# A change to a kernel

A Trainium2 kernel in raw Bass. Each change is traced through the code before it is run; then its result is given, and at the end why.

## The inputs

From the reference program:

~~~python
D_MODEL = 1024
BATCH = 1
SEQ = 512
DEPTH = 1
CHUNK = 64
N_META = 16
Q_BLOCK = 128
EPS = 1e-6
NEG_INF = -1e30
ROPE_BASE = 10000.0
FOX_HEADS = 8
FOX_HEAD_DIM = D_MODEL // (2 * FOX_HEADS)
FOX_WIDTH = FOX_HEADS * FOX_HEAD_DIM
MLA_HEADS = 8
MLA_NOPE_DIM = 64
MLA_ROPE_DIM = 32
MLA_V_DIM = D_MODEL // (2 * MLA_HEADS)
MLA_Q_RANK = D_MODEL // 4
MLA_KV_RANK = D_MODEL // 8
MLA_QK_DIM = MLA_NOPE_DIM + MLA_ROPE_DIM
MLA_WIDTH = MLA_HEADS * MLA_V_DIM
D_MIX = FOX_WIDTH + MLA_WIDTH
IN_SPLITS = (FOX_WIDTH, FOX_WIDTH, FOX_WIDTH, FOX_HEADS, FOX_WIDTH,
             MLA_Q_RANK, MLA_KV_RANK, MLA_ROPE_DIM, MLA_WIDTH)
D_IN = sum(IN_SPLITS)
CTX_LEN = 256
GRID_W = 64
D_MIX_2 = D_MODEL
HEAD_DIM = 64
ATT_HEADS = 8
ATT_KV_HEADS = 2
GQA_GROUP = ATT_HEADS // ATT_KV_HEADS
D_ATT = ATT_HEADS * HEAD_DIM
D_ATT_KV = ATT_KV_HEADS * HEAD_DIM
ATT_SCALE = HEAD_DIM ** -0.5
ROPE_THETA = 10000.0
ROPE_PAIRS = HEAD_DIM // 4
RWKV_HEADS = 8
RWKV_HEAD = 64
D_DECAY_LORA = 64
def setup_inputs(seed=0):
    out = dict(first_inputs(seed))
    for name, value in second_inputs(seed + 1).items():
        if name != "x":
            out[name + "_2"] = value
    return out
def setup_inputs(seed=0):
    import zlib
    import numpy as np
    out = dict(_drawn_inputs(seed))
    spreads = {}
    factors = {'q_norm': 4.3,
     'kv_norm': 2.828,
     'ctx_2': 4.161,
     'c_ctx_2': 3.316,
     'b_ada_2': 7.604,
     'q_gain_2': 8.0,
     'k_gain_2': 8.0,
     'decay_up_2': 8.0,
     'iclr_a0_2': 5.594,
     'iclr_up_2': 3.306,
     'k_k_2': 3.521,
     'k_a_2': 3.224,
     'lnx_g_2': 8.0,
     'lnx_b_2': 54.134,
     'ln1_b_2': 2.947,
     'ln2_b_2': 2.918}
    for name, (base, spread) in spreads.items():
        noise = np.random.default_rng([zlib.crc32(name.encode()), seed]).standard_normal(out[name].shape)
        drawn = base * np.exp(spread * noise) if base else spread * noise
        out[name] = __import__('jax').numpy.asarray(drawn.astype(out[name].dtype))
    for name, factor in factors.items():
        out[name] = (out[name] * factor).astype(out[name].dtype)
    return out
~~~

## The kernel

This version passes the check below. Parts that the changes do not touch are left out, as marked.

~~~python
from contextlib import ExitStack
import concourse.bass as bass
from concourse import mybir
F32 = mybir.dt.float32
U32 = mybir.dt.uint32
BF16 = mybir.dt.bfloat16
ALU = mybir.AluOpType
ACT = mybir.ActivationFunctionType
AX = mybir.AxisListType.X
P = 128
D = 1024
KT = D // P
# ... lines 13 to 19 left out
EXP, CAP = 16, 64
# ... lines 21 to 30 left out
for _name, _w in (("ident", 128), ("ident2", 64), ("causal", 128), ("mcos", 80), ("msin", 80),
# ... lines 32 to 45 left out
VEC = {}
# ... lines 47 to 52 left out
(LOAD, FIRST, PROJ1, FOX, MLAPREP, MLA, OUT1, MOD, PROJ2, QTURN, GQA, RWKV, RWPOST, OUT2, ROUTE, EXPERTS,
 FINAL) = range(17)
N_SCAN = 27
LIVES = [
    ("kept", KEPT, LOAD, FINAL), ("const", NCONST - KEPT, LOAD, RWPOST), ("vec", NVEC, LOAD, FINAL), ("small", 624, LOAD, FINAL),
# ... lines 58 to 70 left out
    ("mod", 96, LOAD, FINAL), ("csil", 16, LOAD, PROJ1), ("adarow", 4 * 512, LOAD, PROJ1), ("ctx", 2 * D, MLA, MOD), ("lnx", 6 * D, OUT1, MOD),
# ... lines 72 to 76 left out
    ("rT", 4 * SEQ, PROJ2, RWPOST), ("kT", 4 * TOK2, PROJ2, RWPOST), ("vT", 4 * TOK2, PROJ2, RWPOST),
    ("wal", TOK2, PROJ2, RWKV), ("gl", TOK2, PROJ2, RWPOST),
    ("mixT2", 4 * 512, GQA, OUT2),
    ("kkT", 4 * TOK2, PROJ2, RWKV), ("kksq", 4 * TOK2, PROJ2, PROJ2), ("kkn", TOK2, PROJ2, QTURN),
    ("lora", 2 * 512, GQA, RWKV), ("gateup", 512, GQA, RWPOST), ("scanc", NSCANC, GQA, RWKV),
    ("yacc", 4 * 512, RWKV, RWPOST), ("scan", N_SCAN * 512, RWKV, RWPOST), ("rwT", 4 * 512, RWKV, OUT2),
] + [
# ... lines 84 to 89 stand in the diff
    ("sg", 512 * 2, EXPERTS, EXPERTS), ("hidT", 2 * 512, EXPERTS, EXPERTS),
    ("ypair", 2 * D, EXPERTS, EXPERTS),
]
NHALF = 128 + 128 + 64
DMA_SCRATCH = 2048
MAXF = (229344 - DMA_SCRATCH - 128) // 4 - RING * SLOT - 64 - NHALF // 2
def place():
    def order(t):
        return t[0] != "xring", t[0] not in ("kept", "vec", "small", "mod"), first.index(t[0]) if t[0] in first else 99, -(t[3] - t[2]), -t[1]
# ... lines 99 to 147 left out
for _e in range(EXP + 1):
    EXP_ORDER += [("gu", _e, 0)] * (_e < EXP) + [("down", _e - 1, 0)] * (_e > 0) + [("gu", _e, 1)] * (_e < EXP)
# ... lines 150 to 159 left out
def unit_list(w):
    def cols(m, lo, n):
        return (m[:, lo:lo + n].rearrange("(k p) n -> p k n", p=P), m.shape[0] // P, n)
    def rows(m, half):
        return m.rearrange("(p k) n -> p k n", k=KT)[:, 4 * half:4 * half + 4, :], 4, D
# ... lines 165 to 177 left out
            units += [rows(w["exp_w_gate_2"][0, e], n), rows(w["exp_w_up_2"][0, e], n)]
        else:
            units += [rows(w["exp_w_down_2"][0, e], n) for n in range(2)]
    return units
STAGES = {
# ... lines 183 to 199 stand in the diff
        ("R1b", 0), ("an", 1), ("ab", 1), ("U0", 0), ("tX0", 1), ("Z1", 1), ("T", 0), ("x1", 1),
        ("rows", 1), ("U1", 0), ("Z2", 1), ("tX1", 1), ("dS1", 0), ("dS2", 0), ("x2", 1), ("lora", 2),
        ("Z3", 1), ("tX2", 1), ("y1", 0), ("x3", 1), ("ak", 1), ("tX3", 1), ("Z4", 1), ("y2", 0),
        ("vnT", 1), ("y3", 0), ("xt4", 1), ("R1a", 1),
    ),
# ... lines 205 to 219 left out
TILES = (1, 2, 0, 3)
# ... lines 221 to 245 left out
def program(nc, w, out):
    at, top = place()
    with ExitStack() as ctx:
# ... lines 249 to 256 left out
        def sem(name):
            if name not in sems:
                sems[name] = ctx.enter_context(nc.semaphore(name))
            return sems[name]
        def stage(name):
            return sem(next(k for k, v in STAGES.items() if name in v))
        def after(name):
            return stage(name), next(v.index(name) + 1 for v in STAGES.values() if name in v)
        def T(name, lo=0, n=None, p=(0, P)):
            off, size = at[name]
            assert lo + (size - lo if n is None else n) <= size, name
            return arena[p[0]:p[1], off + lo:off + (size if n is None else lo + n)]
# ... lines 269 to 279 left out
        def small(n):
            small_at[0] += n
            assert small_at[0] <= 624
            return T("small", small_at[0] - n, n)
        def bank(b, lo=0, n=BANK, p=(0, P)):
            return PS[p[0]:p[1], b * BANK + lo:b * BANK + lo + n]
        def bc(ap, n):
            return ap.unsqueeze(2).broadcast_to([ap.shape[0], ap.shape[1], n])
        def rep(ap, n):
            return ap.unsqueeze(1).broadcast_to([ap.shape[0], n, ap.shape[1]])
# ... lines 290 to 296 left out
        ln2 = ring[:, XSLOTS[(6 * EXP - 6) % XN], 0:2 * D]
# ... lines 298 to 303 left out
        bn_parts = small(12).rearrange("p (c n) -> p c n", n=6)
        bn_both = small(2)
        ln_var, ln_std, ln_rstd, ln_nb = (small(22) for _ in range(4))
        st_sum, st_nmean, st_ss, st_var, st_std, st_rstd, st_nb = (small(6) for _ in range(7))
        nbias, rsum, rinv = (small(32) for _ in range(3))
        gss, gstd, grs = small(44), small(44), small(44)
        mss, mstd, mrs = small(10), small(10), small(10)
        omsc = small(32)
        kah, kao = small(4), small(4)
# ... lines 313 to 318 stand in the diff
        phase_n = {}
        def phase_leave(e):
            e.drain()
            e.sem_inc(sem("phase_left"), 1)
            phase_n[e] = phase_n.get(e, 0) + 1
# ... lines 324 to 330 left out
            def link(ins):
                n[0] += 1
                ins.then_inc(sem(name), 1)
                e.wait_ge(sem(name), n[0])
                return ins
# ... lines 336 to 360 left out
        def _(sp):
            sp.dma_start(T("kept"), w["consts"][:, 0:KEPT]).then_inc(sem("ident_loaded"), 16)
            sp.dma_start(T("vec"), w["vecs"]).then_inc(sem("vec_loaded"), 16)
            xin = T("xin").rearrange("p (t d) -> p t d", d=D)
            sp.dma_start(xin[0:META, 4, :], w["meta"]).then_inc(sem("x_loaded4"), 16)
            sp.dma_start(xin[:, 0, :], w["x"][0, 0:P, :]).then_inc(sem("x_loaded0"), 16)
            for i, (src, k, n) in enumerate(units[:U_EXP]):
                if i == 1:
                    for t in range(1, 4):
                        sp.dma_start(xin[:, t, :], w["x"][0, t * P:(t + 1) * P, :]).then_inc(sem(f"x_loaded{t}"), 16)
                if i == RING:
                    sp.dma_start(T("const"), w["consts"][:, KEPT:NCONST]).then_inc(sem("const_loaded"), 16)
                if i >= RING:
                    sp.wait_ge(*last_read(i - RING))
                if i == UNIT_OF["cqkv"]:
                    sp.dma_start(unit(i)[:, :, 416:424], w["w_in"][0][:, 1536:1544].rearrange("(k p) n -> p k n", p=P))\
                        .then_inc(sem("flog_loaded"), 16)
                sp.dma_start(unit(i)[:, :, 0:416] if i == UNIT_OF["cqkv"] else unit(i), src).then_inc(loaded(i)[0], 16)
            for x, (src, _, _) in enumerate(units[U_EXP:]):
                slot = XSLOTS[x % XN]
                if x >= XN:
                    sp.wait_ge(*last_read(U_EXP + x - XN))
                elif slot == SCAN_SLOT:
                    for name, n in SCAN_TOTAL.items():
                        sp.wait_ge(sem(name), n)
                    sp.dma_start(T("x2"), x1_dram).then_inc(sem("x1_back"), 16)
# ... lines 387 to 392 stand in the diff
                elif slot < 8:
                    sp.wait_ge(sem("phase_left"), 4 * 7)
                elif slot == 8:
                    sp.wait_ge(sem("y_done"), 8)
                else:
                    for i, t in enumerate(TILES):
                        sp.wait_ge(sem("xn_ready"), i + 1)
                        sp.dma_start(xn_dram[t * P:(t + 1) * P, :], T("xn", t * D, D)).then_inc(sem("xn_saved"), 16)
                    sp.wait_ge(sem("phase_left"), 4 * 8)
                    sp.wait_ge(sem("rows_in"), 16)
                sp.dma_start(unit(U_EXP + x), src).then_inc(loaded(U_EXP + x)[0], 16)
            sp.wait_ge(sem("down_half"), EXP - 1)
            sp.dma_start(ln2, w["ln2"].broadcast_to([P, 2 * D])).then_inc(sem("ln2_loaded"), 16)
            for i, t in enumerate((0, 2, 1, 3)):
                sp.wait_ge(sem("out_ready"), i + 1)
                sp.dma_start(out[0, t * P:(t + 1) * P, :], T("x2").rearrange("p (t d) -> p t d", d=D)[:, t, :])\
                    .then_inc(sem("out_stored"), 16)
            sp.wait_ge(sem("out_stored"), 64)
        def tile_stats(dve, link, src, i, name):
            dve.bn_stats(bn_parts[:, 0, :], src[:, 0:512])
            link(dve.bn_stats(bn_parts[:, 1, :], src[:, 512:1024]))
            link(dve.bn_aggr(bn_both, bn_parts))
            dve.tensor_scalar(ln_var[:, i:i + 1], bn_both[:, 1:2], LN_EPS, None, ALU.add)\
                .then_inc(stage(f"{name}_var"), 1)
            dve.wait_ge(*after(f"{name}_std"))
            link(dve.reciprocal(ln_rstd[:, i:i + 1], ln_std[:, i:i + 1]))
            link(dve.scalar_tensor_tensor(out=ln_nb[:, i:i + 1], in0=bn_both[:, 0:1], scalar=-1.0,
                                          in1=ln_rstd[:, i:i + 1], op0=ALU.mult, op1=ALU.mult))
# ... lines 421 to 510 left out
        def att_act(act, kind):
            for i in range(PAIRS + 3):
                if i >= 3:
# ... lines 514 to 517 left out
                    act.activation(factor[:, G % 2, :], bank(7, P, P), ACT.Copy).then_inc(sem("factor_out"), 1)
                if i < PAIRS:
                    G, qt = BASE[kind] + i, i // 4
                    for r in range(2):
# ... lines 522 to 525 left out
                        act.activation(probs[kind][:, G % 2, r, 0:att_width(kind, qt)], att_scores(kind, qt, r), ACT.Exp,
                                       bias=nbias[:, m:m + 1], accum_out=rsum[:, m:m + 1])\
# ... lines 528 to 568 left out
        def att_pool(pool, kind, gate):
            for p in range(PAIRS):
# ... lines 571 to 575 left out
                if gate is None:
                    pool.tensor_copy(to, bc(rinv[:, 2 * p:2 * p + 2], 64)).then_inc(sem("scaled_ready"), 1)
                    continue
                pool.tensor_tensor(to,
                                   gate[:, p // 4, p % 4 * P:p % 4 * P + P].rearrange("p (r n) -> p r n", r=2),
                                   bc(rinv[:, 2 * p:2 * p + 2], 64), ALU.mult).then_inc(sem("scaled_ready"), 1)
# ... lines 582 to 688 left out
        def jobs_pe(pe, phase, before=None):
# ... lines 690 to 713 left out
        def job_empty(e, is_act, name, i, s):
# ... lines 715 to 725 left out
            if name == "fk":
                for q in range(2):
                    half = (q * 64, q * 64 + 64)
# ... lines 729 to 775 left out
            if name == "mk":
                for q in range(2):
                    half = (q * 64, q * 64 + 64)
                    copy(mkT[0:64, 2 * i + q, 0:264], bank(A, 0, 264, half))
                    ins = copy(mkT[0:64, 2 * i + q, 264:528], bank(B, 0, 264, half))
# ... lines 781 to 793 left out
        def jobs_empty(e, which, phase, after=None, behind=None):
            for n, (ph, name, i, eng) in enumerate(JOBS):
# ... lines 796 to 803 left out
                if name == "rw":
                    e.wait_ge(sem("slot_act"), emptied(n)[1])
                    e.sem_inc(sem("raw_ready"), 1)
# ... lines 807 to 810 left out
        ident = C("ident")
# ... lines 812 to 815 left out
        mod = T("mod").rearrange("p (c v) -> p c v", v=2)
        ctxr = T("ctx").rearrange("p (t d) -> p t d", d=D)
        lnx = T("lnx").rearrange("p (t d) -> p t d", d=D)
        def qn(t):
            return T("qrot", t * 512, 512) if t < 3 else T("gsq")
        mixT2 = T("mixT2").rearrange("p (k t) -> p k t", t=SEQ)
        rwT = T("rwT").rearrange("p (k t) -> p k t", t=SEQ)
        x2 = T("x2").rearrange("p (t d) -> p t d", d=D)
# ... lines 824 to 829 stand in the diff
        slot_first = T("picked", 40, 8)
        HALVES = (0, 64 + EXP)
        top_val = T("ln1", 1024, 64, HALVES)
        top_pos = T("ln1", 1088, 64, HALVES).bitcast(U32)
        top_tok = T("ln1", 1152, 64, HALVES)
        top_other = T("ln1", 1216, 64, HALVES)
# ... lines 836 to 854 left out
        def pcol(b, d, half=0):
            return (2 * b + d) * BANK + half * 256
        def pair(b, half=0):
            return PS[:, 2 * b * BANK:(2 * b + 2) * BANK].rearrange("p (d n) -> p d n", d=2)[:, :, half * 256:
                                                                                            half * 256 + 256]
        def pair4(b, half=0):
            return PS[:, 2 * b * BANK:(2 * b + 2) * BANK].rearrange("p (d s n) -> p d s n", d=2, n=64)[
                :, :, half * 4:half * 4 + 4, :]
# ... lines 863 to 869 left out
        def masks(name, i=0):
            return C(name, i * 256, 256).rearrange("p (s n) -> p s n", n=64).unsqueeze(1).broadcast_to([P, 2, 4, 64])
# ... lines 872 to 914 left out
        def rwkv_pe(pe, mixed):
# ... lines 916 to 935 left out
            def split(x, where, width=64, part=0):
                def block(d, j, q):
                    i, o = half_other(where, j, q)
                    lo = (4 * o + 2 * d + j // 2) * width + part * 64
                    return x[i * 64:i * 64 + 64, lo:lo + 64]
                return block
# ... lines 942 to 1013 left out
            for g in range(-2, 12):
# ... lines 1015 to 1044 left out
                if now == 11:
                    turn_y(0)
                    pe.wait_ge(*after("boosted0"))
# ... lines 1048 to 1058 left out
                if now == 11:
                    pe.wait_ge(*after("boosted1"))
# ... lines 1061 to 1065 left out
                    mm.then_inc(stage("gt1_rep"), 1)
# ... lines 1067 to 1125 left out
            pe.wait_ge(*after("gt1_ready"))
# ... lines 1127 to 1133 left out
            pe.wait_ge(*after("boosted3"))
# ... lines 1135 to 1142 left out
        def experts_pe(pe):
            def gather(p):
                pe.wait_ge(sem("rows_in"), 16 * (p + 1))
                for half in range(2):
                    if p >= 1:
                        pe.wait_ge(sem("xin_dve" if half else "xin_act"), p)
# ... lines 1149 to 1211 left out
            def last_scatter():
                pe.wait_ge(sem("hotT_ready"), EXP // 2)
                for t, n in ((2, 0), (2, 1), (3, 0)):
                    rows_to_sum(t, n)
                pe.wait_ge(sem("y_left"), EXP)
# ... lines 1217 to 1223 left out
            for e in range(EXP + 1):
# ... lines 1225 to 1228 left out
                if e == EXP:
                    pe.wait_ge(sem("added"), 8 * (EXP // 2 - 1))
# ... lines 1231 to 1252 left out
        def rwkv_dve(dve, link):
# ... lines 1254 to 1258 left out
                dve.tensor_tensor_scan(W["P"][:, 0:256], C("seg", 0, 256), W["sg"][:, 0:256], 0.0, ALU.mult, ALU.add)
                return dve.tensor_tensor_scan(W["P"][:, 256:512][:, ::-1], C("seg", 256, 256)[:, ::-1],
                                              W["sg"][:, 256:512][:, ::-1], 0.0, ALU.mult, ALU.add)
# ... lines 1262 to 1293 left out
            def boosted(i):
                dve.wait_ge(*after(f"bonus{i}"))
                dve.tensor_tensor(boost(i).rearrange("p j (c n) -> p j c n", n=64),
                                  bank(BONUS_BANK[i]).rearrange("p (j c n) -> p j c n", j=4, n=64),
                                  vT[:, :, 4 + 2 * TILES[i]:6 + 2 * TILES[i], :], ALU.mult).then_inc(stage(f"boosted{i}"), 1)
# ... lines 1299 to 1405 left out
        def _(pe):
# ... lines 1407 to 1446 left out
            def turn_normed(i, A):
# ... lines 1448 to 1450 left out
                mm.then_inc(sem("h_turned"), 1)
            for t in range(4):
                if t == 2:
                    pe.wait_ge(sem("hT_ready"), 2)
                    pe.wait_ge(sem("hT_act"), 2)
# ... lines 1456 to 1467 left out
            def needs_hT(name, i):
                if name == "gkv":
                    if i == 2:
                        turn_normed(5, 6)
                    pe.wait_ge(sem("hT_ready"), max(i + 1, 3 + i if i < 4 else 0))
                    pe.wait_ge(sem("hT_act"), max(i + 1, 3 + i if i < 4 else 0))
# ... lines 1474 to 1476 left out
            def turn_heads(t):
# ... lines 1478 to 1483 left out
                mm = pe.transpose(bank(b, 0, P), gkv[:, t, 0:P], ident)
                if t >= 2:
                    for j in range(4):
                        mm = pe.transpose(bank(2 + b, j * P, P), qn(t - 2)[:, j * P:j * P + P], ident)
# ... lines 1488 to 1506 left out
            phase_end(pe)
            def mixed(i, n, ks=range(KT)):
                t = TILES[i]
                for k in ks:
                    lhs = mixT2[:, k, t * P:t * P + P] if k < 4 else rwT[:, k - 4, t * P:t * P + P]
# ... lines 1512 to 1549 stand in the diff
                at = 64 * (t // 2)
                mm = pe.matmul(bank(2 * TILES[2], t % 2 * P, P, (at, at + EXP)), aff[:, t, :], ident, start=True, stop=True)
            mm.then_inc(stage("aff_turned"), 1)
            pe.wait_ge(*after("rank_ready"))
            for half, (tok, val) in enumerate(((top_tok, top_val), (top_tok, top_other))):
                rows = slice(64 * half, 64 * half + EXP)
                for q in range(2):
                    which = ident[rows, 64 * half + q:64 * half + EXP:2]
                    for what, lo in ((tok, 0), (val, 8)):
                        mm = pe.matmul(bank(1 + 2 * half, lo, 8, (64 * q, 64 * q + 64)), what[rows, :], which,
                                       start=True, stop=True)
            mm.then_inc(stage("rank_turned"), 1)
# ... lines 1562 to 1564 left out
        def _(act):
# ... lines 1566 to 1568 left out
            def xT_half(t, A):
                act.wait_ge(sem("x_turned"), t + 2)
                for k in range(4):
                    ins = act.activation(xT[:, k, META + t * P:META + t * P + P], bank(A, k * P, P), ACT.Copy,
                                         scale=T("vec", VEC["norm_pre"][0] + k, 1))
# ... lines 1574 to 1590 left out
            def log_of_forget(name, i):
                if (name, i) == ("fv", 1):
# ... lines 1593 to 1598 left out
                    act.sem_inc(stage("mss_ready"), 1)
# ... lines 1600 to 1608 left out
                link(act.activation(lz, lz, ACT.Exp, scale=-1.0))
                act.activation(lz, lz, ACT.Ln, bias=1.0).then_inc(stage("logf_ready"), 1)
# ... lines 1611 to 1626 left out
            def hT_half(i):
                act.wait_ge(sem("h_turned"), i + 1)
                v, A = (1, 6 - 2 * i) if i < 2 else (0, 2 * i - 4)
                for k in range(4):
                    ins = act.activation(hT[:, k, i * P:i * P + P], bank(A, k * P, P), ACT.Identity,
                                         scale=omsc[:, 8 * v + k:8 * v + k + 1], bias=mod[:, k, v:v + 1])
                ins.then_inc(sem("hT_act"), 1)
# ... lines 1634 to 1646 left out
            def last_hT(name, i):
# ... lines 1648 to 1650 left out
                if (name, i) == ("gq", 3):
                    act.wait_ge(sem("hT_ready"), 6)
# ... lines 1653 to 1658 left out
            for t in range(6):
                act.wait_ge(sem("qk_turned"), t + 1)
                b = t % 2
                half = t // 3 * 64
# ... lines 1663 to 1689 left out
            def affine(i):
                act.wait_ge(sem("rw_cols"), i + 1)
                for j in range(4):
                    ins = act.activation(of_tile(rwT, i)[:, j, :], bank(TURN_BANK[i], j * P, P), ACT.Identity,
                                         scale=T("vec", VEC["lnx_g"][0] + j, 1), bias=T("vec", VEC["lnx_b"][0] + j, 1))
# ... lines 1695 to 1697 left out
            for g in range(-2, 12):
# ... lines 1699 to 1724 left out
                if runs("U1e", now):
                    needs(act, ("U1", now))
                    signal(act.activation(both("U"), pair(1, 1), ACT.Copy), "U1e", now)
# ... lines 1728 to 1730 left out
                if runs("XT1", near):
                    needs(act, ("tX1", near), ("x1", near))
                    signal(act.activation(both("XT"), pair(3, 0), ACT.Copy), "XT1", near)
                if runs("XT2", near):
                    needs(act, ("tX2", near), ("x2", near))
                    signal(act.activation(both("XT"), pair(3, 0), ACT.Copy), "XT2", near)
                if now == 10:
                    squared(0)
                if runs("tsg", ahead):
                    needs(act, ("sga", ahead))
                    signal(act.activation(W["sg"], W["sg"], ACT.Tanh, scale=0.5), "tsg", ahead)
                if runs("ta", ahead):
                    needs(act, ("aa", ahead))
                    signal(act.activation(W["a"], W["a"], ACT.Tanh, scale=0.5), "ta", ahead)
                if runs("XT3", near):
                    needs(act, ("tX3", near), ("x3", near))
                    signal(act.activation(both("XT"), pair(3, 0), ACT.Copy), "XT3", near)
                if runs("Ei", ahead):
                    needs(act, ("scan", ahead), ("al", ahead - 1), ("rt", ahead - 1), ("wc", ahead - 1))
                    signal(act.activation(inner(Ei), W["P"].rearrange("p (s n) -> p s n", n=64), ACT.Exp, scale=-DECAY), "Ei", ahead)
                if now == 10:
                    squared(1)
                if runs("vn", near):
                    needs(act, ("vnT", near), ("R1a", near - 1), ("dS1", near - 1), ("y2", near - 1))
                    signal(act.activation(both("vN"), pair(3, 0), ACT.Copy), "vn", near)
# ... lines 1756 to 1760 left out
                if runs("Ev", ahead):
                    needs(act, ("scan", ahead), ("bt", ahead - 1), ("kd", ahead - 1))
                    signal(act.activation(W["Ev"], W["P"], ACT.Exp, scale=DECAY), "Ev", ahead)
                if runs("kf", ahead):
                    needs(act, ("ta", ahead), ("ak", ahead - 1), ("rows", ahead - 1))
                    for j in range(4):
                        ins = act.activation(both4("kd")[:, :, j, :], both4("a")[:, :, j, :], ACT.Identity, scale=kah[:, j:j + 1],
                                             bias=kao[:, j:j + 1])
# ... lines 1769 to 1771 left out
            act.wait_ge(*after("gt1_rep"))
            act.activation(T("grow"), PS[:, 6 * BANK:8 * BANK], ACT.Copy).then_inc(stage("gt1_ready"), 1)
            squared(2)
            squared(3)
            root_y(2)
            root_y(3)
# ... lines 1778 to 1800 stand in the diff
            def xin_half(p):
                act.wait_ge(sem("gathered"), 2 * p + 1)
                for k in range(4):
                    ins = act.activation(xinT[:, p % 2, k, :], bank(4, k * P, P), ACT.Identity,
                                         scale=omsc[:, 16 + k:17 + k], bias=mod[:, 24 + k, 0:1])
                ins.then_inc(sem("xin_act"), 1)
            xin_half(0)
            for e in range(EXP + 1):
                if e:
# ... lines 1810 to 1812 left out
                    act.activation(T("hidT", ((e - 1) % 2) * 512, 512), bank(2), ACT.Copy)\
                        .then_inc(sem("hidT_ready"), 1)
                if e % 2 and e < EXP - 1:
                    xin_half(e // 2 + 1)
                if e < EXP:
# ... lines 1818 to 1824 left out
            def row_sum(t):
                act.wait_ge(sem("scattered"), 4 * EXP - 8 + 2 * t + 2)
                act.activation(x2[:, t, :], summed(t), ACT.Copy, accum_out=ln_rstd[:, 18 + t:19 + t])\
                    .then_inc(stage(f"o{t}_sum"), 1)
            def row_squares(t):
                act.wait_ge(*after(f"o{t}_mean"))
                act.activation(x2[:, t, :], summed(t), ACT.Square, bias=ln_nb[:, 18 + t:19 + t],
# ... lines 1832 to 1841 left out
        def _(dve):
            link = chain(dve, "dve_chain")
            dve.memset(T("small"), 1.0).then_inc(stage("small_clear"), 1)
# ... lines 1845 to 1864 left out
            dve.tensor_tensor(xT[:, :, 0:META], bank(2, 0, P).rearrange("p (k t) -> p k t", t=META),
                              bc(T("vec", VEC["norm_pre"][0], 8), META), ALU.mult).then_inc(sem("xT_dve"), 1)
# ... lines 1867 to 1977 left out
            def hT_half(i):
                dve.wait_ge(sem("h_turned"), i + 1)
# ... lines 1980 to 1983 left out
                ins.then_inc(sem("hT_ready"), 1)
# ... lines 1985 to 2011 left out
            dve.wait_ge(sem("hT_act"), 6)
# ... lines 2013 to 2053 left out
            for i in range(14):
# ... lines 2055 to 2059 left out
                link(dve.scalar_tensor_tensor(out=nb[:, lo:770], in0=nb[:, lo:770], scalar=0.5,
                                              in1=r[:, lo + 1:771], op0=ALU.mult, op1=ALU.subtract))
# ... lines 2062 to 2108 left out
            normed_keys(3)
            phase_end(dve)
            ka = T("vec", VEC["k_a"][0], 4)
            dve.tensor_scalar(kah, ka, 0.5, None, ALU.mult)
            dve.tensor_scalar(kao, ka, -0.5, 1.0, ALU.mult, ALU.add).then_inc(sem("ka_ready"), 1)
            att_dve(dve, "gqa", mixT2)
# ... lines 2115 to 2158 stand in the diff
            dve.tensor_tensor(aff, aff, bc(rri, EXP), ALU.mult).then_inc(stage("aff_ready"), 1)
            dve.wait_ge(*after("aff_turned"))
            work = [T("ln1", b * 256, 256, HALVES) for b in range(2)]
            for lo in (0, 64):
                ins = dve.tensor_copy(work[0][lo:lo + EXP, :], bank(2 * TILES[2], 0, 256, (lo, lo + EXP)))
# ... lines 2164 to 2173 left out
            second = slice(64, 64 + EXP)
# ... lines 2175 to 2177 left out
            dve.tensor_copy(top_tok[second, :], top_val[second, :]).then_inc(stage("rank_ready"), 1)
            dve.wait_ge(*after("rank_turned"))
# ... lines 2180 to 2184 left out
            link(dve.tensor_tensor(slot_tok, slot_tok, rest[:, 0:8], ALU.subtract))
# ... lines 2186 to 2188 left out
            dve.sem_inc(sem("rows_named"), 1)
# ... lines 2190 to 2197 left out
            def xin_half(p):
                dve.wait_ge(sem("gathered"), 2 * p + 2)
                for k in range(4, 8):
                    ins = dve.tensor_scalar(xinT[:, p % 2, k, :], bank(5, (k - 4) * P, P), omsc[:, 16 + k:17 + k],
                                            mod[:, 24 + k, 0:1], ALU.mult, ALU.add)
# ... lines 2203 to 2214 left out
            def mean_out(t):
                c = slice(18 + t, 19 + t)
                dve.wait_ge(*after(f"o{t}_sum"))
                dve.tensor_scalar(ln_nb[:, c], ln_rstd[:, c], -1.0 / D, None, ALU.mult).then_inc(stage(f"o{t}_mean"), 1)
# ... lines 2219 to 2232 left out
            def stats_out(t):
                c = slice(18 + t, 19 + t)
                dve.wait_ge(sem("scattered"), 4 * EXP - 8 + 2 * t + 2)
# ... lines 2236 to 2238 left out
                dve.tensor_scalar(ln_var[:, c], bn_both[:, 1:2], LN_EPS, None, ALU.add).then_inc(stage(f"o{t}_var"), 1)
# ... lines 2240 to 2286 left out
        def _(pool):
# ... lines 2288 to 2292 left out
            pool.tensor_copy(unit_half, C("ident")).then_inc(sem("halves_made"), 1)
# ... lines 2294 to 2311 left out
            pool.dma_start(mqT[QK:QK + 4, :, :], rep(w["chunk_rows"][:, 0:SEQ], 8)).then_inc(sem("side_rows"), 16)
# ... lines 2313 to 2319 left out
            pool.dma_start(T("norm_post"), w["norm_post"].broadcast_to([P, D])).then_inc(sem("npost_loaded"), 16)
# ... lines 2321 to 2326 left out
            pool.wait_ge(sem("hT_ready"), 6)
            pool.wait_ge(sem("hT_act"), 6)
            pool.wait_ge(sem("x1_saved"), 64)
            pool.dma_start(T("gains"), w["gains"].broadcast_to([P, 128])).then_inc(sem("gains_loaded"), 16)
# ... lines 2331 to 2391 left out
                    for j in range(4):
                        pool.tensor_scalar(rk_prod(j), rT[:, j, :], T("vec", VEC["r_k"][0] + j, 1), None, ALU.mult)\
                            .then_inc(sem("pool_chain"), 1)
                        pool.wait_ge(sem("pool_chain"), j + 1)
                        pool.tensor_tensor(rk_prod(j), rk_prod(j), kT[:, j, CTX:TOK2], ALU.mult).then_inc(stage(f"rk{j}"), 1)
# ... lines 2397 to 2402 stand in the diff
            phase_end(pool)
            pool.wait_ge(sem("rows_named"), 1)
            pool.wait_ge(sem("xn_saved"), 64)
            for p in range(EXP // 2):
                if p:
# ... lines 2408 to 2410 left out
def constants():
# ... lines 2412 to 2415 left out
    c["ident"][:] = p == n128
# ... lines 2417 to 2436 left out
        before = (s < o) if d == 0 else (s > o)
# ... lines 2438 to 2509 left out
~~~

## The check

Each version is built for the chip and then run in the instruction-level simulator with its race detector on. The run must end, and the outputs must be finite and agree with the reference within bounds. A version can fail by a data race, a semaphore race, a deadlock, NaN or inf, wrong values, a read of memory that it has not written, or a refusal by the build. The simulator fills memory that was never written with NaN and refuses most reads of bytes that still belong to an earlier tile. The race detector takes semaphore waits and drains, with what follows from them, as order. Queue order serves between TensorE's matmuls and transposes, except in the row-tile case below; on another engine it does not order a compute instruction's write after an earlier compute instruction's read, whatever the distance. It also counts as data races, when nothing orders them, two engines on one PSUM bank and 32-partition quadrant, reads included; two matmuls from different row tiles of one tiling mode into one bank and quadrant; and two Pool instructions in which different Q7 cores both read or both write the same 16 partitions, the cores being counted from each operand's start partition. A wait on an engine's compute instruction covers its earlier compute instructions. Most reads of SBUF or PSUM bytes last written under another tensor's name are refused, padding included.

## Change 1, to the kernel above

~~~diff
--- before.py
+++ after.py
@@ -84,6 +84,8 @@
     ("x2", 4 * D, RWPOST, FINAL), ("ln1", 2 * D, RWPOST, ROUTE),
     ("grow", D, RWPOST, ROUTE), ("tokrow", 512, ROUTE, EXPERTS), ("grow2", D, OUT2, EXPERTS),
     ("xn", 4 * D, OUT2, ROUTE), ("h2T", 2 * D, OUT2, ROUTE), ("router", 128, RWPOST, ROUTE),
+    ("lncol", 8, RWPOST, ROUTE), ("folded", 3 * 128, OUT2, ROUTE), ("foldsum", 48, OUT2, ROUTE), ("lconst", 48, OUT2, ROUTE),
+    ("lbase", 64, OUT2, ROUTE),
     ("aff", 64, OUT2, ROUTE), ("picked", 48, ROUTE, EXPERTS),
     ("hotT", 2 * 512, EXPERTS, EXPERTS), ("xrows", D, EXPERTS, EXPERTS),
     ("xinT", 2 * KT * P, EXPERTS, EXPERTS), ("xring", 4 * SLOT, OUT2, EXPERTS), ("xlate", SLOT, ROUTE, EXPERTS), ("xlast", SLOT, EXPERTS, EXPERTS),
@@ -183,17 +185,17 @@
     "dve_stage": (
         "small_clear x4_var x0_var x1_var x2_var x3_var mvar_ready flog_ready cq_scaled hs0_var hs1_var ys0_var hs2_var ys1_var hs3_var "
         "ys2_var hs4_var ys3_var hs5_var gvar_ready kkn_ready "
-        "yc0 yc1 yvar0 yn0 yvar1 yn1 boosted0 boosted1 yc2 yc3 yvar2 yn2 yvar3 yn3 boosted2 boosted3 z0_var f0_var z1_var f1_var z2_var f2_var z3_var f3_var logits_in aff_ready rank_ready  "
+        "yc0 yc1 yvar0 yn0 yvar1 yn1 boosted0 boosted1 yc2 yc3 yvar2 yn2 yvar3 yn3 boosted2 boosted3 z0_var folds_summed f0_var z1_var f1_var z2_var f2_var z3_var f3_var logits_in aff_ready rank_ready  "
         "o0_var o1_mean o2_var o1_var o3_mean o3_var ").split(),
     "act_stage": (
         "x4_ss x4_std x0_ss x0_std x1_ss x1_std x2_ss x2_std x3_ss x3_std mss_ready mstd_ready logf_ready hs0_std hs1_std ys0_ss ys0_std hs2_std ys1_ss ys1_std "
         "hs3_std ys2_ss ys2_std hs4_std ys3_ss ys3_std hs5_std gstd_ready "
-        "ysq0 ysq1 ystd0 ystd1 gt1_ready ysq2 ysq3 ystd2 ystd3 z0_std f0_std z1_std f1_std z2_std f2_std z3_std f3_std aff_exp gt2_ready  "
+        "ysq0 ysq1 ystd0 ystd1 gt1_ready ysq2 ysq3 ystd2 ystd3 z0_std f0_std lconst_ready z1_std f1_std z2_std f2_std z3_std f3_std aff_exp gt2_ready  "
         "o1_sum o0_std o1_ss o3_sum o2_std o1_std o3_ss o3_std ").split(),
     "pool_stage": (
         "rk0 rk1 rk2 rk3 ").split(),
     "pe_stage": (
-        "bonus0 bonus1 gt1_rep bonus2 bonus3 gt2_rep aff_turned rank_turned ").split(),
+        "bonus0 bonus1 gt1_rep bonus2 bonus3 lconst_rep gt2_rep aff_turned rank_turned ").split(),
 }
 SCAN_STEP = {
     "pe": (
@@ -313,6 +315,7 @@
         wcs = (small(8), small(8))
         yst, yvar, ystd = small(32), small(32), small(32)
         rmx, rsm, rri = small(4), small(4), small(4)
+        lscale, unit_col = small(4), small(1)
         m8 = small(8)
         ada_sum = small(16).rearrange("p (b c) -> p b c", b=2)
         block = ctx.enter_context(nc.Block())
@@ -387,6 +390,7 @@
                     sp.dma_start(T("ln1"), w["ln1"].broadcast_to([P, 2 * D])).then_inc(sem("ln1_loaded"), 16)
                     sp.dma_start(T("router"), w["router_w_2"][0].rearrange("(p k) e -> p k e", k=KT))\
                         .then_inc(sem("ln1_loaded"), 16)
+                    sp.dma_start(T("lncol"), w["ln1"][0, D:2 * D].rearrange("(p k) -> p k", k=KT)).then_inc(sem("ln1_loaded"), 16)
                     sp.wait_ge(sem("phase_left"), 4 * 7)
                 elif slot < RING:
                     sp.wait_ge(*last_read(max(i for i in range(U_EXP) if i % RING == slot)))
@@ -824,6 +828,8 @@
         xn = T("xn").rearrange("p (t d) -> p t d", d=D)
         h2T = T("h2T").rearrange("p (b k t) -> p b k t", b=2, k=KT)
         router = T("router").rearrange("p (k e) -> p k e", e=EXP)
+        folded = T("folded").rearrange("p (w e k) -> p w e k", w=3, k=KT)
+        logit_bank = 2 * TILES[0]
         aff = T("aff").rearrange("p (t e) -> p t e", e=EXP)
         slot_tok, slot_gate = T("picked", 0, 8), T("picked", 8, 8)
         slot_row = T("picked", 16, 8).bitcast(U32)
@@ -1512,38 +1518,43 @@
                     mm = pe.matmul(bank(2 * t + n), lhs, unit(U_OUT2 + n)[:, k, :], start=(k == 0), stop=(k == KT - 1))
                 return mm
             rwkv_pe(pe, mixed)
-            def turn_xn(i):
+            def turn_u(i):
                 t = TILES[i]
-                pe.wait_ge(sem("xn_ready"), i + 1)
+                pe.wait_ge(sem("u_ready"), i + 1)
                 for k in range(KT):
                     mm = pe.transpose(bank(2 * t + k // 4, k % 4 * P, P), xn[:, t, k * P:k * P + P], ident)
-                mm.then_inc(sem("h_turned"), 1)
+                    if k % 4 == 3:
+                        mm.then_inc(sem("u_turned"), 1)
             def logits(i):
-                pe.wait_ge(sem("hT_ready"), 6 + i + 1)
-                pe.wait_ge(sem("hT_act"), 6 + i + 1)
-                if i == 0:
-                    pe.wait_ge(sem("ln1_loaded"), 32)
                 for k in range(KT):
-                    mm = pe.matmul(bank(2 * TILES[0], TILES[i] * EXP, EXP), h2T[:, i % 2, k, :], router[:, k, :],
+                    if k % 4 == 0:
+                        pe.wait_ge(sem("u_left"), 2 * i + k // 4 + 1)
+                    mm = pe.matmul(bank(logit_bank, TILES[i] * EXP, EXP), h2T[:, i % 2, k, :], folded[:, 0, :, k],
                                    start=(k == 0), stop=(k == KT - 1))
                 mm.then_inc(sem("logits_of"), 1)
-            turn_xn(0)
+            def folds():
+                pe.wait_ge(sem("u_left"), 2)
+                pe.wait_ge(*after("folds_summed"))
+                pe.matmul(bank(logit_bank, 4 * EXP, 48), unit_col.broadcast_to([P, P]), T("foldsum"), start=True, stop=True)\
+                    .then_inc(stage("lconst_rep"), 1)
+            turn_u(0)
             for n in range(2):
                 mm = mixed(2, n)
             mm.then_inc(sem("y_done"), 1)
-            turn_xn(1)
+            turn_u(1)
+            folds()
             logits(0)
             for n in range(2):
                 mm = mixed(3, n)
             mm.then_inc(sem("y_done"), 1)
-            turn_xn(2)
+            turn_u(2)
             logits(1)
             for c in range(8):
                 mm = pe.matmul(bank(2 * TILES[1] + c // 4, (c % 4) * P, P), mod[:, 40 + c, 0:1].broadcast_to([P, P]), ident,
                                start=True, stop=True)
             mm.then_inc(stage("gt2_rep"), 1)
             logits(2)
-            turn_xn(3)
+            turn_u(3)
             logits(3)
             pe.wait_ge(*after("aff_ready"))
             for t in range(4):
@@ -1778,23 +1789,35 @@
             affine(2)
             affine(3)
             phase_end(act)
-            def h2T_half(i):
-                act.wait_ge(sem("h_turned"), 6 + i + 1)
+            def u_out(i):
                 if i >= 2:
                     act.wait_ge(sem("logits_of"), i - 1)
-                for k in range(4):
-                    ins = act.activation(h2T[:, i % 2, k, :], bank(2 * TILES[i], k * P, P), ACT.Identity,
-                                         scale=omsc[:, 16 + k:17 + k], bias=mod[:, 24 + k, 0:1])
-                ins.then_inc(sem("hT_act"), 1)
+                for half in range(2):
+                    act.wait_ge(sem("u_turned"), 2 * i + half + 1)
+                    act.activation(h2T[:, i % 2, 4 * half:4 * half + 4, :], bank(2 * TILES[i] + half).rearrange("p (k t) -> p k t", k=4),
+                                   ACT.Copy).then_inc(sem("u_left"), 1)
+            def normed_rows(i):
+                t = TILES[i]
+                act.wait_ge(sem("f_ready"), i + 1)
+                act.wait_ge(sem("u_turned"), 2 * i + 2)
+                act.activation(xn[:, t, :].rearrange("p (k m) -> p m k", k=KT), x2[:, t, :].rearrange("p (m k) -> p m k", k=KT),
+                               ACT.Identity, scale=ln_rstd[:, 10 + i:11 + i], bias=ln_nb[:, 10 + i:11 + i])\
+                    .then_inc(sem("xn_ready"), 1)
             for t in range(4):
                 if t:
-                    h2T_half(t - 1)
+                    u_out(t - 1)
+                    normed_rows(t - 1)
+                if t == 2:
+                    act.wait_ge(*after("lconst_rep"))
+                    act.activation(T("lconst"), bank(logit_bank, 4 * EXP, 48), ACT.Copy).then_inc(stage("lconst_ready"), 1)
                 tile_root(act, 6 + t, f"z{t}")
+                if t == 3:
+                    u_out(3)
                 tile_root(act, 10 + t, f"f{t}")
-            h2T_half(3)
             act.dma_start(T("tokrow"), w["tokrow"].broadcast_to([P, SEQ])).then_inc(sem("late_rows_loaded"), 16)
             act.wait_ge(*after("logits_in"))
             act.activation(T("aff"), T("aff"), ACT.Exp).then_inc(stage("aff_exp"), 1)
+            normed_rows(3)
             act.wait_ge(*after("gt2_rep"))
             act.activation(T("grow2"), PS[:, 2 * TILES[1] * BANK:(2 * TILES[1] + 2) * BANK], ACT.Copy).then_inc(stage("gt2_ready"), 1)
             phase_end(act)
@@ -2115,44 +2138,58 @@
             phase_end(dve)
             rwkv_dve(dve, link)
             phase_end(dve)
-            def h2T_half(i):
-                dve.wait_ge(sem("h_turned"), 6 + i + 1)
-                if i >= 2:
-                    dve.wait_ge(sem("logits_of"), i - 1)
-                for k in range(4, KT):
-                    ins = dve.tensor_scalar(h2T[:, i % 2, k, :], bank(2 * TILES[i] + 1, (k - 4) * P, P), omsc[:, 16 + k:17 + k],
-                                            mod[:, 24 + k, 0:1], ALU.mult, ALU.add)
-                ins.then_inc(sem("hT_ready"), 1)
+            def logit_base(i):
+                base = T("lbase", 16 * i, 16)
+                link(dve.scalar_tensor_tensor(out=base, in0=T("lconst", 16, 16), scalar=ln_rstd[:, 10 + i:11 + i], in1=T("lconst", 32, 16),
+                                              op0=ALU.mult, op1=ALU.add))
+                link(dve.scalar_tensor_tensor(out=base, in0=T("lconst", 0, 16), scalar=ln_nb[:, 10 + i:11 + i], in1=base,
+                                              op0=ALU.mult, op1=ALU.add))
+            def logits_out(i):
+                dve.wait_ge(sem("logits_of"), i + 1)
+                link(dve.scalar_tensor_tensor(out=aff[:, TILES[i], :], in0=bank(logit_bank, TILES[i] * EXP, EXP),
+                                              scalar=lscale[:, i:i + 1], in1=T("lbase", 16 * i, 16), op0=ALU.mult, op1=ALU.add))
             dve.wait_ge(sem("x1_back"), 16)
             dve.wait_ge(*after("gt1_ready"))
-            dve.wait_ge(sem("ln1_loaded"), 32)
+            dve.wait_ge(sem("ln1_loaded"), 48)
             for i, t in enumerate(TILES):
                 x = x2[:, t, :]
                 dve.wait_ge(sem("y_done"), 4 + i + 1)
                 link(dve.tensor_tensor(xn[:, t, :], PS[:, t * 1024:t * 1024 + 1024], T("grow"), ALU.mult))
                 link(dve.scalar_tensor_tensor(out=x, in0=x, scalar=ALPHA, in1=xn[:, t, :], op0=ALU.mult, op1=ALU.add))
-                if i:
-                    h2T_half(i - 1)
+                if i == 3:
+                    dve.wait_ge(*after("lconst_ready"))
+                    for j in range(3):
+                        logit_base(j)
+                    logits_out(0)
                 c = slice(6 + i, 7 + i)
                 dve.bn_stats(bn_parts[:, 0, :], x[:, 0:512])
                 link(dve.bn_stats(bn_parts[:, 1, :], x[:, 512:1024]))
                 link(dve.bn_aggr(bn_both, bn_parts))
                 dve.tensor_scalar(ln_var[:, c], bn_both[:, 1:2], LN_EPS, None, ALU.add).then_inc(stage(f"z{i}_var"), 1)
-                link(dve.scalar_tensor_tensor(out=x, in0=x, scalar=bn_both[:, 0:1], in1=T("ln1", 0, D),
-                                              op0=ALU.subtract, op1=ALU.mult))
+                u = xn[:, t, :].rearrange("p (k m) -> p m k", k=KT)
+                dve.scalar_tensor_tensor(out=u, in0=x.rearrange("p (m k) -> p m k", k=KT), scalar=bn_both[:, 0:1],
+                                         in1=T("ln1", 0, D).rearrange("p (m k) -> p m k", k=KT),
+                                         op0=ALU.subtract, op1=ALU.mult).then_inc(sem("u_ready"), 1)
+                dve.wait_ge(sem("u_ready"), i + 1)
+                if i == 0:
+                    dve.wait_ge(sem("router_folded"), 3)
+                    dve.tensor_reduce(T("foldsum"), T("folded").rearrange("p (c k) -> p c k", k=KT), AX, ALU.add)\
+                        .then_inc(stage("folds_summed"), 1)
                 dve.wait_ge(*after(f"z{i}_std"))
                 link(dve.reciprocal(ln_rstd[:, c], ln_std[:, c]))
-                link(dve.scalar_tensor_tensor(out=x, in0=x, scalar=ln_rstd[:, c], in1=T("ln1", D, D),
+                link(dve.scalar_tensor_tensor(out=x.rearrange("p (m k) -> p m k", k=KT), in0=u, scalar=ln_rstd[:, c],
+                                              in1=T("ln1", D, D).rearrange("p (m k) -> p m k", k=KT),
                                               op0=ALU.mult, op1=ALU.add))
+                if i == 3:
+                    logits_out(1)
                 tile_stats(dve, link, x, 10 + i, f"f{i}")
-                dve.tensor_scalar(xn[:, t, :].rearrange("p (k m) -> p m k", k=KT), x.rearrange("p (m k) -> p m k", k=KT),
-                                  ln_rstd[:, 10 + i:11 + i], ln_nb[:, 10 + i:11 + i], ALU.mult, ALU.add)\
-                    .then_inc(sem("xn_ready"), 1)
-            h2T_half(3)
-            dve.wait_ge(sem("logits_of"), 4)
-            lg = bank(2 * TILES[0], 0, 64).rearrange("p (t e) -> p t e", e=EXP)
-            link(dve.tensor_reduce(rmx, lg, AX, ALU.max))
-            dve.tensor_tensor(aff, lg, bc(rmx, EXP), ALU.subtract).then_inc(stage("logits_in"), 1)
+                dve.sem_inc(sem("f_ready"), 1)
+                link(dve.tensor_tensor(lscale[:, i:i + 1], ln_rstd[:, c], ln_rstd[:, 10 + i:11 + i], ALU.mult))
+            logit_base(3)
+            logits_out(2)
+            logits_out(3)
+            link(dve.tensor_reduce(rmx, aff, AX, ALU.max))
+            dve.tensor_tensor(aff, aff, bc(rmx, EXP), ALU.subtract).then_inc(stage("logits_in"), 1)
             dve.wait_ge(*after("aff_exp"))
             link(dve.tensor_reduce(rsm, aff, AX, ALU.add))
             link(dve.reciprocal(rri, rsm))
@@ -2397,6 +2434,12 @@
             pool.wait_ge(sem("lora_loaded"), 48)
             pool.wait_ge(sem("gate_loaded"), 16)
             phase_end(pool)
+            pool.wait_ge(sem("ln1_loaded"), 48)
+            by_expert = router.rearrange("p k e -> p e k")
+            pool.tensor_tensor(folded[:, 0], by_expert, rep(omsc[:, 16:24], EXP), ALU.mult).then_inc(sem("router_folded"), 1)
+            pool.tensor_tensor(folded[:, 2], by_expert, rep(mod[:, 24:32, 0], EXP), ALU.mult).then_inc(sem("router_folded"), 1)
+            pool.wait_ge(sem("router_folded"), 2)
+            pool.tensor_tensor(folded[:, 1], folded[:, 0], rep(T("lncol"), EXP), ALU.mult).then_inc(sem("router_folded"), 1)
             for i, t in enumerate(TILES):
                 pool.wait_ge(sem("xn_ready"), i + 1)
                 pool.tensor_scalar(x2[:, t, :], x2[:, t, :], ALPHA, None, ALU.mult)
~~~

### Trace

1. The hunks in order.
- LIVES gains `lncol`, `folded`, `foldsum`, `lconst` and `lbase`, 8 + 384 + 48 + 48 + 64 = 552 words.
- STAGES: `folds_summed` enters after `z0_var`, `lconst_ready` after `f0_std`, `lconst_rep` after `bonus3`.
- `small` grows by `lscale` (4) and `unit_col` (1).
- SP loads `lncol`, so `ln1_loaded` totals 48.
- Views `folded` and `logit_bank` = 2*TILES[0] = 2.
- PE: `turn_u`, new `logits` on the folded router, `folds` into bank 2 columns 64..111.
- ACT: `u_out`, `normed_rows`, a copy of the constants at `t == 2`, `u_out(3)` between z3 and f3.
- DVE: `logit_base`, `logits_out`, u written into `xn` in permuted order, `f_ready`, `lscale`.
- Pool: three products into `folded`, counted by `router_folded`.

2. Who writes `unit_col`? It has no writer of its own. `dve.memset(T("small"), 1.0)` covers all 624 words under the name `small`, so the column is 1.0 and the matmul with `unit_col.broadcast_to([P, P])` sums `foldsum` over the partitions. The printed `small` calls come to 595 with the new five, and `assert small_at[0] <= 624` leaves 29 for the hidden lines. Nothing printed breaks this.

3. The algebra. u = (x - mean)*g, x_new = u*r1 + b, and the normed row is x_new*r2 + nb2. The logit is r1*r2*(u·folded0) + r2*(b·folded0) + nb2*sum(folded0) + sum(folded2). `logit_base` uses `lconst` 16..31 times `ln_rstd`, plus 32..47, plus 0..15 times `ln_nb`; `lscale` is the product of the two rstds. The indices w = 0, 1, 2 match Pool's three writes. For the layout, u in `xn` is "(k m)" with feature m*8+k, so transpose chunk k puts feature p*8+k on partition p, as `lncol` and `router` with "(p k)" do. The values agree.

4. Pool's products. `ln1_loaded` 48 is waited on before `router` and `lncol` are read. The third product reads `folded[:, 0]` after `router_folded` reaches 2. DVE waits for 3 before its reduce, and PE waits for `folds_summed` before reading `foldsum`. No PSUM operand is on Pool. The chain is ordered.

5. Stage counters. `after(name)` returns the index plus one in its list, so each engine must increment in list order. DVE list: `boosted3` is 37, `z0_var` 38, `folds_summed` 39, `f0_var` 40, `z1_var` 41, `f1_var` 42. The code at i = 0 issues z0_var, then the reduce with `folds_summed`, then f0_var from `tile_stats`. At i = 1 it issues z1_var and f1_var. Code and list agree. PE list: `bonus3` 5, `lconst_rep` 6, `gt2_rep` 7; `folds()` comes after `rwkv_pe` and before the gate matmuls, so this agrees too.

6. ACT list: the first ten are x4 to x3, `logf_ready` is 13, `gstd_ready` 28, `ystd3` 37, `z0_std` 38, `f0_std` 39, `lconst_ready` 40, `z1_std` 41, `f1_std` 42, `z2_std` 43. The code issues `tile_root` z0 and f0 at t = 0, then at t = 1 `u_out(0)`, `normed_rows(0)`, z1, f1. Only at `if t == 2:` comes the copy with `.then_inc(stage("lconst_ready"), 1)`. Its place in the code is after f1; its place in the list is before z1. Does that matter?

7. First trip. ACT increments to 38 for z0; DVE waits `after("z0_std")` = 38 and passes. DVE raises f0_var to 40, ACT answers f0 with 39, and DVE's `after("f0_std")` = 39 passes. DVE then does `dve.sem_inc(sem("f_ready"), 1)`. PE's `turn_u(0)` gives `u_turned` 2. ACT at t = 1 runs `u_out(0)` (`u_left` 2, no `logits_of` wait at i = 0), then `normed_rows(0)` with `f_ready` 1. All of it proceeds.

8. Second trip. DVE raises z1_var to 41. ACT's `tile_root(act, 7, "z1")` produces z1_std, bringing act_stage from 39 to 40. DVE's wait is `dve.wait_ge(*after(f"z{i}_std"))` with i = 1, which asks for 41. The count is 40. The next ACT instruction is `tile_root(act, 11, "f1")`. Its body is left out, but its name and its pairing with `tile_stats` make it read `ln_var`, announced by f1_var = 42. DVE gives f1_var only inside `tile_stats`, after the z1_std wait. ACT waits for DVE stage 42 and DVE for ACT stage 41.

9. Can anything else raise act_stage to 41? The only ACT increments left are f1_std and `lconst_ready`, both behind the f1 root in ACT program order. PE, Pool and SP increment other semaphores. PE has `lconst_rep` done, finishes `y_done` 8 and then waits in `turn_u(2)` for `u_ready` 3, which DVE never gives. The cycle stands.

10. Bank 2 sharing. PE issues `logits(0)` right after `folds()`, waiting only on `u_left`. ACT's copy of `bank(logit_bank, 4 * EXP, 48)` waits for `lconst_rep`, which covers the folds matmul and PE's earlier ones, but not `logits(0)` after it. The Trainium skill's PSUM page says two engines on one bank and quadrant collide whatever the columns, so this copy is unordered against `logits(0)`. DVE's `logits_out(0)`, after `logits_of` 1, likewise meets PE's `logits(1)` writing bank 2. Both are real hazards, but the ACT copy lies at t = 2 and the DVE read at i = 3, beyond the stall in step 8.

11. Accesses before the stall. `folds` writes bank 2 only after `u_left` 2, when ACT has read banks 2 and 3. `normed_rows(0)` overwrites `xn` tile 1 after `u_turned` 2 and `f_ready` 1, which cover PE's transposes and DVE's reads of u. Pool scales `x2` only after `xn_ready`. None of these races.

12. Weighing. The bank 2 conflicts of step 10 would count if reached, and a check that judged the program without running it could name them. The counter mismatch of step 8 holds on every schedule and comes earlier: DVE waits for act_stage 41 while ACT holds at 40, waiting for f1_var. The forecast is a deadlock.

Verdict before the run: it deadlocks (chance of passing: 2 in 100).

### Result

The version deadlocked.

~~~text
DeadlockException: Deadlock detected!
simulate(): machine quiescent with 54 timeline(s) still parked — deadlock:
  core 0 I-10823: parked on SemWait { wait: SyncWait { sync_type: semaphore, id: 149, ant_name: Some("dve_stage"), wait_mode: sem_ge_imm, wait_value: Some(42), wait_reg: None }, receive_overhead_ns: 8 }
  core 0 I-13304: parked on SemWait { wait: SyncWait { sync_type: semaphore, id: 181, ant_name: Some("act_stage"), wait_mode: sem_ge_imm, wait_value: Some(41), wait_reg: None }, receive_overhead_ns: 7 }
[cut]
~~~

## Trying a fix

Step 8 found it: I-10823, waiting for `dve_stage` 42, is ACT's f1 root, likely; I-13304, waiting for `act_stage` 41, is DVE's z1_std wait. `lconst_ready` must follow `f1_std` in STAGES. Step 10's two bank 2 conflicts become reachable, so both are mended too.

~~~diff
--- before.py
+++ after.py
@@ -191,5 +191,5 @@
         "x4_ss x4_std x0_ss x0_std x1_ss x1_std x2_ss x2_std x3_ss x3_std mss_ready mstd_ready logf_ready hs0_std hs1_std ys0_ss ys0_std hs2_std ys1_ss ys1_std "
         "hs3_std ys2_ss ys2_std hs4_std ys3_ss ys3_std hs5_std gstd_ready "
-        "ysq0 ysq1 ystd0 ystd1 gt1_ready ysq2 ysq3 ystd2 ystd3 z0_std f0_std lconst_ready z1_std f1_std z2_std f2_std z3_std f3_std aff_exp gt2_ready  "
+        "ysq0 ysq1 ystd0 ystd1 gt1_ready ysq2 ysq3 ystd2 ystd3 z0_std f0_std z1_std f1_std lconst_ready z2_std f2_std z3_std f3_std aff_exp gt2_ready  "
         "o1_sum o0_std o1_ss o3_sum o2_std o1_std o3_ss o3_std ").split(),
     "pool_stage": (
@@ -1536,5 +1536,5 @@
                 pe.wait_ge(sem("u_left"), 2)
                 pe.wait_ge(*after("folds_summed"))
-                pe.matmul(bank(logit_bank, 4 * EXP, 48), unit_col.broadcast_to([P, P]), T("foldsum"), start=True, stop=True)\
+                pe.matmul(bank(logit_bank + 1, 4 * EXP, 48), unit_col.broadcast_to([P, P]), T("foldsum"), start=True, stop=True)\
                     .then_inc(stage("lconst_rep"), 1)
             turn_u(0)
@@ -1810,5 +1810,5 @@
                 if t == 2:
                     act.wait_ge(*after("lconst_rep"))
-                    act.activation(T("lconst"), bank(logit_bank, 4 * EXP, 48), ACT.Copy).then_inc(stage("lconst_ready"), 1)
+                    act.activation(T("lconst"), bank(logit_bank + 1, 4 * EXP, 48), ACT.Copy).then_inc(stage("lconst_ready"), 1)
                 tile_root(act, 6 + t, f"z{t}")
                 if t == 3:
@@ -2146,5 +2146,5 @@
                                               op0=ALU.mult, op1=ALU.add))
             def logits_out(i):
-                dve.wait_ge(sem("logits_of"), i + 1)
+                dve.wait_ge(sem("logits_of"), 4)
                 link(dve.scalar_tensor_tensor(out=aff[:, TILES[i], :], in0=bank(logit_bank, TILES[i] * EXP, EXP),
                                               scalar=lscale[:, i:i + 1], in1=T("lbase", 16 * i, 16), op0=ALU.mult, op1=ALU.add))
@@ -2161,5 +2161,4 @@
                     for j in range(3):
                         logit_base(j)
-                    logits_out(0)
                 c = slice(6 + i, 7 + i)
                 dve.bn_stats(bn_parts[:, 0, :], x[:, 0:512])
@@ -2181,12 +2180,10 @@
                                               in1=T("ln1", D, D).rearrange("p (m k) -> p m k", k=KT),
                                               op0=ALU.mult, op1=ALU.add))
-                if i == 3:
-                    logits_out(1)
                 tile_stats(dve, link, x, 10 + i, f"f{i}")
                 dve.sem_inc(sem("f_ready"), 1)
                 link(dve.tensor_tensor(lscale[:, i:i + 1], ln_rstd[:, c], ln_rstd[:, 10 + i:11 + i], ALU.mult))
             logit_base(3)
-            logits_out(2)
-            logits_out(3)
+            for j in range(4):
+                logits_out(j)
             link(dve.tensor_reduce(rmx, aff, AX, ALU.max))
             dve.tensor_tensor(aff, aff, bc(rmx, EXP), ALU.subtract).then_inc(stage("logits_in"), 1)
~~~

z1_std becomes 40 and f1_std 41, matching ACT's order. Bank 3 is free after `u_left` 2 until `rank_turned`, so the constants no longer share a bank with the logits. DVE reads the logits in bank 2 only after the fourth logits group, which needs `u_ready` 4 and `u_left` 8 but none of the moved reads. No storage or semaphore is added. The risk left is a hidden fault in the left-out lines or the new tiles' placement. Chance of passing: 80 in 100.

The patched version passed the check.

The run confirms the patched version as a whole; it was not run on a chip. It cures the cycle, but no run tested the bank 3 move or the later reads alone. It gives up the DVE reads of the first two tiles' logits inside the loop: all four now wait for `logits_of` 4. That wait also separates `logits_out(2)` from `logits(3)`, a pair in bank 2 that step 10 does not name.

## Why change 1 failed

The rule comes from the code. `after(name)` turns a name's place in its `STAGES` list into the value waited for, so each engine must increment its stage semaphore in list order. Before the change, `act_stage` listed z and f roots alternately, as ACT issued them, and DVE read the logits only after `logits_of` 4.

A chip would hang too: these are real semaphore waits, and the Trainium skill's page on debugging hangs names unsatisfiable waits as a cause. Not run on a chip.

The trace in hindsight. The forecast was right. Steps 6 and 8 decided it.

Step 9 is false in "The only ACT increments left are f1_std and `lconst_ready`": z2_std, f2_std, z3_std, f3_std, aff_exp, gt2_ready and the eight names from o1_sum to o3_std are left as well. All are behind the f1 root, so the cycle stands.

Step 8 rested on the left-out body of `tile_root`; the parked wait on `dve_stage` settles that doubt.

The bank 2 conflicts of step 10 were not reached by the failing run. The patched version does not have them: the constants go to `bank(logit_bank + 1, 4 * EXP, 48)`, and DVE reads the logits only after all four groups are written.

To carry over. When a name is added to an ordered list that supplies semaphore values, compare its position with where the owning engine issues the increment, trip by trip, and recount the waits on the names after it.
